# A change to a kernel

A Trainium2 kernel in Tile. Each change is traced through the code before it is run; then its result is given, and at the end why.

## The inputs

From the reference program:

~~~python
D_MODEL = 1024
BATCH = 1
SEQ = 256
DEPTH = 2
MLA_HEADS = 8
MLA_NOPE = 64
MLA_ROPE = 32
MLA_V = 64
Q_LORA = 384
KV_LORA = 256
ROPE_BASE = 10000.0
DSA_HEADS = 8
DSA_DIM = 64
IDX_HEADS = 8
IDX_DIM = 32
TOPK_MAX = 256
D_MIX = MLA_HEADS * MLA_V + DSA_HEADS * DSA_DIM
N_EXPERTS = 16
N_GROUPS = 4
EXPERTS_PER_GROUP = N_EXPERTS // N_GROUPS
TOP_K_EXPERTS = 2
GROUP_SCORE_K = 2
D_FF_EXPERT = 512
ALPHA = (2.0 * DEPTH) ** 0.25
BETA = (8.0 * DEPTH) ** -0.25
Q_BLOCK = 128
LN_EPS = 1e-5
RMS_EPS = 1e-6
SPLIT_SIZES = (Q_LORA, KV_LORA, MLA_ROPE, DSA_HEADS * DSA_DIM, DSA_DIM, DSA_DIM,
               IDX_HEADS * IDX_DIM, IDX_DIM, IDX_HEADS)
SPLIT_POINTS = tuple(int(v) for v in np.cumsum(SPLIT_SIZES)[:-1])
IN_COLS = int(sum(SPLIT_SIZES))
DSA_V_START = int(sum(SPLIT_SIZES[:5]))
N_A_LAYERS = DEPTH // 2
N_B_LAYERS = DEPTH - N_A_LAYERS
HG_HEADS = 8
HG_DIM = D_MODEL // HG_HEADS
HG_CHUNK = 32
SW_Q_HEADS = 16
SW_KV_HEADS = 4
SW_WINDOW = 128
REL_BUCKETS = 32
def setup_inputs(seed=0):
    out = dict(first_inputs(seed))
    for name, value in second_inputs(seed + 1).items():
        if name != "x":
            out[name + "_2"] = value
    return out
def setup_inputs(seed=0):
    import zlib
    import numpy as np
    out = dict(_drawn_inputs(seed))
    spreads = {}
    factors = {'q_norm_g': 8.0,
     'kv_norm_g': 8.0,
     'router_bias': 3.987,
     'hgrn_lb_logits_2': 4.801,
     'hgrn_gnorm_w_2': 30.892,
     'swa_sinks_2': 24.175,
     'rel_bias_2': 4.093,
     'ffn_conv_b_2': 8.0}
    for name, (base, spread) in spreads.items():
        noise = np.random.default_rng([zlib.crc32(name.encode()), seed]).standard_normal(out[name].shape)
        drawn = base * np.exp(spread * noise) if base else spread * noise
        out[name] = __import__('jax').numpy.asarray(drawn.astype(out[name].dtype))
    for name, factor in factors.items():
        out[name] = (out[name] * factor).astype(out[name].dtype)
    return out
~~~

## The kernel

This version passes the check below. Parts that the changes do not touch are left out, as marked.

~~~python
from contextlib import ExitStack
import ml_dtypes
import numpy as np
import concourse.bass as bass
import concourse.tile as tile
from concourse import mybir
from concourse._compat import with_exitstack
F32 = mybir.dt.float32
F32R = mybir.dt.float32r
BF = mybir.dt.bfloat16
U32 = mybir.dt.uint32
I32 = mybir.dt.int32
# ... lines 13 to 15 left out
D = 1024
T = 256
KD = D // 128
ALPHA = 4.0 ** 0.25
LN_EPS = 1e-5
RMS_EPS = 1e-6
# ... lines 22 to 29 stand in the diff
    c[:, C_ID:C_ID + 128] = np.eye(128)
    c[:, C_MGT:C_MGT + 128] = r[None, :] > r[:, None]
# ... lines 32 to 34 left out
    for b in range(2):
        ang = (np.arange(128, dtype=np.float32) + 128 * b)[:, None] * inv[None, :]
        o = C_ROPE + b * 48
# ... lines 38 to 57 stand in the diff
    lb = 16 + (np.log(d / np.float32(16)) / np.float32(np.log(8.0)) * 16).astype(np.int32)
    bk = np.where(u < 16, u, np.minimum(lb, 31))
# ... lines 60 to 65 left out
    def k(s, k, t=slice(None)):
        return s.t[k // 4][:, k % 4, t]
class Whole:
    def __init__(s, tile):
        s.t = tile
    def k(s, k, t=slice(None)):
# ... lines 72 to 78 stand in the diff
        s.cp = e(tc.tile_pool(name="cp", bufs=1))
        s.ring = e(tc.tile_pool(name="ring", bufs=s.RING))
        s.ring2, s.turn = None, -1
        s.after = []
        s.st = e(tc.tile_pool(name="st", bufs=1))
        s.dr = e(tc.tile_pool(name="dr", bufs=1, space=bass.MemoryType.DRAM))
        s.ps = e(tc.tile_pool(name="ps", bufs=4, space=bass.MemoryType.PSUM))
        s.consts()
    def pa(s, name="pa"):
# ... lines 88 to 93 stand in the diff
            s.turn += 1
            if s.turn % (s.RING + s.RING2) >= s.RING:
                pool = s.ring2
        return pool.tile([128, 2048], F32, tag="raw", name="raw")
    def raw3(s, k, n, src):
        v = s.raw()[:, :k * n].rearrange("p (k n) -> p k n", k=k)
        s.tc.keep_in_program_order(s.nc.sync.dma_start(v, src))
        return v
# ... lines 102 to 106 left out
    def split(s, h, l, src, g=None):
        nc = s.nc
        with ExitStack() as es:
# ... lines 110 to 114 left out
            else:
                nc.scalar.activation(h, src, AF.Copy, scale=g)
# ... lines 117 to 127 stand in the diff
            for i, (x, w) in enumerate(((xh, H), (xh, L), (xl, H))):
                n = H.shape[1]
# ... lines 130 to 132 left out
    def tr(s, out, in_):
        k = in_.shape[0]
        return s.nc.tensor.transpose(out, in_, s.ident[:k, :k])
# ... lines 136 to 138 left out
    def consts(s):
        nc, A = s.nc, s.A
        s.xn = s.st.tile([128, 2, D], F32, name="xn")
# ... lines 142 to 145 left out
        s.c = c
# ... lines 147 to 152 stand in the diff
        s.mgtb = s.cp.tile([128, 128], BF, name="mgtb")
        nc.vector.tensor_copy(s.mgtb, s.mgt)
        s.eps = s.cp.tile([128, 2], F32, name="eps")
        nc.vector.memset(s.eps[:, 0:1], LN_EPS)
# ... lines 157 to 182 stand in the diff
        keep(nc.vector.tensor_tensor(s.rwhl[:, :, 16:32], rw, h.bitcast(F32), op=ALU.subtract))
    def late_consts(s):
        nc, A = s.nc, s.A
# ... lines 186 to 188 left out
        row = t[:88, 0:512].rearrange("p (l i c) -> p l i c", l=2, i=2)
        oh, rbt, rvec = t[:33, 512:896], t[:33, 896:912], t[:16, 1024:1408]
        v.memset(rbt, NEG / 8.0)
# ... lines 192 to 202 stand in the diff
        v.tensor_copy(s.conv, p[:, :352].rearrange("p (l a k) -> p l a k", l=2, a=4))
        p = s.pb()
# ... lines 205 to 216 left out
        pv = p.rearrange("p (a t) -> p a t", a=4)
# ... lines 218 to 220 left out
        s.nc.vector.tensor_tensor(l, pv, h.bitcast(F32), op=ALU.subtract)
    def xT(s):
        s.xh, s.xl = s.new_xT()
# ... lines 224 to 226 left out
    def load_gb(s, pool, g, b, tag="gb"):
        gb = pool.tile([128, 2, D], F32, tag=tag, name="gb")
# ... lines 229 to 254 stand in the diff
            else:
                nc.sync.dma_start(out[b * 128:(b + 1) * 128, sl], s.xn[:, b, sl])
        s.after = [()] + [(sq.ins, last.ins)] * 4
    def rms(s, p, n, pool):
        nc = s.nc
        m = pool.tile([128, 4], F32, tag="rms", name="rms", bufs=4)
        j = pool.tile([128, 384], F32, tag="rmsn", name="rmsj", bufs=2)
        nc.scalar.activation(j[:, :n], p, AF.Square, accum_out=m[:, 0:1])
        nc.scalar.activation(m[:, 1:2], m[:, 0:1], AF.Sqrt, scale=1.0 / n, bias=s.eps[:, 1:2])
        nc.vector.reciprocal(m[:, 2:3], m[:, 1:2])
        return m[:, 2:3]
    def rope(s, dst, p, b, H, pool):
        nc = s.nc
        o = C_ROPE + b * 48
        bc = lambda c0: s.c[:, None, o + c0:o + c0 + 16].to_broadcast([128, H, 16])
        t = pool.tile([128, 4, 2, 32], F32, tag="ropet", name="ropet", bufs=2)
        a, w = t[:, :H, 0], t[:, :H, 1]
        x1, x2 = p[:, :, 0:16], p[:, :, 16:32]
        nc.vector.tensor_tensor(a[:, :, 0:16], x1, bc(0), op=ALU.mult)
        nc.vector.tensor_tensor(a[:, :, 16:32], x2, bc(0), op=ALU.mult)
        nc.vector.tensor_tensor(w[:, :, 0:16], x2, bc(16), op=ALU.mult)
        nc.vector.tensor_tensor(w[:, :, 16:32], x1, bc(32), op=ALU.mult)
        nc.vector.tensor_tensor(dst, a, w, op=ALU.add)
    def attn_probs(s, score, scale, pool, bias=None, sink=None):
        nc = s.nc
        sm = pool.tile([128, 4, 8], F32, tag="sm", name="sm", bufs=3)
        mx, nm, su, rc = sm[:, 0], sm[:, 1], sm[:, 2], sm[:, 3]
        pp = {}
        for b in range(2):
# ... lines 284 to 290 left out
            for e in range(2):
# ... lines 292 to 294 left out
                    src = pool.tile([128, 2, S], F32, tag=f"lg{b}", name="lg", bufs=2)
# ... lines 296 to 313 left out
                for a in range(2):
                    nc.vector.tensor_scalar(pn[:, a], pn[:, a], rc[:, o + a:o + a + 1], None, op0=ALU.mult)
                    pp[b, 2 * a + e] = pn[:, a]
# ... lines 317 to 340 stand in the diff
        xh, xl = s.xh, s.xl
        w = A["w_in"][li].rearrange("(k p) c -> p k c", p=128)
# ... lines 343 to 350 stand in the diff
            nc.sync.dma_start(rm[:, :, 0:128], w[:, :, 1184:1312])
# ... lines 352 to 355 left out
            for k0 in range(0, 8, 2):
                H, L = s.hl(2, 392)
                s.split(H[:, :, 0:256], L[:, :, 0:256], rkv[:, k0:k0 + 2])
                s.split(H[:, :, 256:392], L[:, :, 256:392], rm[:, k0:k0 + 2, 64:200])
                units.append((k0, H, L))
            pk = [s.pa("pk") for _ in range(2)]
# ... lines 362 to 383 stand in the diff
                for kk0 in range(0, 4, 2):
                    H, L = s.hl(2, 384)
                    s.split(H, L, rqa[:, kk0:kk0 + 2])
                    units.append((k0 + kk0, H, L))
            pq = [s.pa("pq") for _ in range(2)]
            qah = mp.tile([128, 3, T], F32R, name="qah")
# ... lines 390 to 395 stand in the diff
                nc.scalar.activation(n, pq[b][:, :384], AF.Copy, scale=r)
                s.tr_hl(n, 3, qah[:, :, b * 128:(b + 1) * 128], qal[:, :, b * 128:(b + 1) * 128])
            pr = s.pb("pr")
# ... lines 399 to 408 stand in the diff
                    q = slice(32 * r, 32 * r + 32)
# ... lines 410 to 417 left out
            H, L = s.hl(2, 512)
            for k in range(2):
                s.split(H[:, k], L[:, k], ru[:, 0, k], kg(k))
            for cb in range(4):
# ... lines 422 to 424 left out
                nc.scalar.activation(kT[0:64, 2 * cb], p[0:64, :T], AF.Copy)
                v.tensor_copy(kT[0:64, 2 * cb + 1], p[64:128, :T])
# ... lines 427 to 433 stand in the diff
                nc.scalar.activation(V[:, b], p, AF.Copy)
            mh, ml = s.new_xT()
            def index_scores(b):
                S = 128 * (b + 1)
                acc = mp.tile([128, S], F32, tag=f"acc{b}", name="acc")
                for r in range(4):
                    p = s.pb("px")
                    pv = p[:, :2 * S].rearrange("p (a s) -> p a s", a=2)
                    for a in range(2):
                        s.mm(pv[:, a], iqT[:, a, b * 128:(b + 1) * 128], ikT[:, r, :S], True, True)
                    rv = mp.tile([128, 2, S], F32, tag=f"p{b}", name="rel", bufs=4)
                    nc.scalar.activation(rv, pv, AF.Relu, scale=32.0 ** -0.5)
                    for a in range(2):
                        h = r + 4 * a
                        if r == 0 and a == 0:
                            v.tensor_scalar(acc, rv[:, a], iw[:, b, h:h + 1], 0.0, op0=ALU.mult, op1=ALU.add)
                        else:
                            v.scalar_tensor_tensor(acc, rv[:, a], iw[:, b, h:h + 1], acc, op0=ALU.mult, op1=ALU.add)
                dg = slice(b * 128, (b + 1) * 128)
                v.scalar_tensor_tensor(acc[:, dg], s.mgt, NEG, acc[:, dg], op0=ALU.mult, op1=ALU.add)
                return acc
# ... lines 455 to 470 left out
            def q_up(g):
                wq = A["w_q_up"][li].rearrange("(k p) c -> p k c", p=128)
                rq = s.raw3(3, 384, wq[:, :, g * 384:(g + 1) * 384])
                units = []
                for k0, n in ((0, 2), (2, 1)):
                    H, L = s.hl(n, 384)
                    for k in range(n):
# ... lines 478 to 496 stand in the diff
                            lambda: s.mm(pv[:, S - 128:S], s.negI, s.mgtb, False, True)]
                return s.attn_probs(score, 96.0 ** -0.5, mp)
            def mla_out(g, pp):
# ... lines 500 to 527 stand in the diff
                rd = s.raw3(8, 256, w[:, :, 672 + 256 * g:928 + 256 * g])
                for cb in range(2):
                    s.proj_w1(8, rd, xh, xl, cb, lambda _, p: nc.scalar.activation(dqT[g][:, cb], p, AF.Copy))
# ... lines 531 to 537 stand in the diff
            pp2 = dsa_probs(0)
            mla_out(1, pp1)
# ... lines 540 to 548 stand in the diff
            t = slice(tb * 128, (tb + 1) * 128)
            cs = slice(q * 512, (q + 1) * 512)
# ... lines 551 to 554 left out
        for k0 in range(0, nk, 2):
            r = s.raw3(2, D, wv[:, k0:k0 + 2])
            for kk in range(2):
                H, L = s.hl(1, D)
# ... lines 559 to 568 left out
        for tb in range(2):
            for q in range(2):
# ... lines 571 to 576 stand in the diff
            s.tr(p[:, j * 128:(j + 1) * 128], n[:, j * 128:(j + 1) * 128])
# ... lines 578 to 589 stand in the diff
        n = src.shape[2]
        H, L = s.hl(8, 128)
        f = lambda t: t.rearrange("p k (r n) -> p k r n", r=rep)
        s.split(f(H), f(L), src[:, :, None, :].to_broadcast([128, 8, rep, n]))
        p = s.pb()
# ... lines 595 to 607 stand in the diff
        s.after = []
        R = mp.tile([128, 10, 32], F32, name="R")
        aff, bi, va, t0, ov, ga, wk, sel = (R[:, i].rearrange("p (b e) -> p b e", b=2) for i in range(8))
# ... lines 611 to 613 left out
        m8 = R[:, 9].rearrange("p (a b k) -> p a b k", a=2, b=2)
        gs = mp.tile([128, 3, 2, 8], F32, name="gsc")
# ... lines 616 to 626 stand in the diff
        v.tensor_tensor(pr[:, :, :, 0:3], g[:, :, :, 0:3], g[:, :, :, 1:4], op=ALU.add)
        v.tensor_tensor(pr[:, :, :, 3:5], g[:, :, :, 0:2], g[:, :, :, 2:4], op=ALU.add)
# ... lines 629 to 643 left out
        v.tensor_tensor(selb, wk, va, op=ALU.not_equal)
        v.tensor_tensor(sel, wk, va, op=ALU.not_equal)
        pk = s.pb("prk")
# ... lines 647 to 654 left out
        v.tensor_tensor(ga, sel, aff, op=ALU.mult)
# ... lines 656 to 666 left out
        nc, A = s.nc, s.A
# ... lines 668 to 703 left out
    def moe(s, li):
# ... lines 705 to 723 stand in the diff
                es_ = slice(4 * g, 4 * g + 4)
                P = mp.tile([128, 2, 4, 64], F32R, tag="P", name="P")
# ... lines 726 to 778 left out
            def down(p, ac):
# ... lines 780 to 786 stand in the diff
                for k0 in (0, 2):
                    r = [s.raw3(2, D, wv[e][:, k0:k0 + 2]) for e in range(2)]
                    for kk in range(2):
                        k = k0 + kk
                        for dh in range(2):
                            for e in range(2):
                                s.mm(po[dh][e * 64:(e + 1) * 64], aT[:, k, e], r[e][:, kk, dh * 512:(dh + 1) * 512],
                                     k == 0, k == 3)
                oh, ol = (s.st.tile([128, 2, 512], F32R, tag=n, name=n, bufs=3) for n in ("xh", "xl"))
# ... lines 796 to 805 stand in the diff
            def combine(p, oh, ol):
                for b in range(2):
                    for dh in range(2):
                        py = s.pb("py")
                        spread(p, b, dh, py, oh, ol)
                        add(b, dh, py)
            acs, os_ = {}, {}
            gen = slots(0)
            for p in range(8):
# ... lines 815 to 821 left out
                if p == 1:
                    s.overflow(li, ga, ov, rs, cnt)
# ... lines 824 to 841 stand in the diff
        v = nc.vector
# ... lines 843 to 870 stand in the diff
                        st[nm] = hp.tile([128, 2, T], F32, tag=nm, name=nm, bufs=2)
                if i == 2:
                    st["q"] = s.raw3(8, 256, w[:, :, 256 * j:256 * (j + 1)])
                Q, K, F = st["Q"], st["K"], st["F"]
                def ev_f(cb, p):
                    h = 2 * j + cb
                    nc.scalar.activation(F[:, cb], p, AF.Sigmoid)
                    v.tensor_scalar(F[:, cb], F[:, cb], lb[:, 5, h:h + 1], lb[:, 0, h:h + 1],
                                    op0=ALU.mult, op1=ALU.add)
                    v.tensor_scalar(K[:, cb], F[:, cb], -1.0, 1.0, op0=ALU.mult, op1=ALU.add)
# ... lines 881 to 887 stand in the diff
                    for b in range(2):
# ... lines 889 to 891 left out
            def levels(j, st):
                Q, K, F = st["Q"], st["K"], st["F"]
# ... lines 894 to 900 stand in the diff
                Tt = hp.tile([128, 2, T], F32, tag="Tt", name="Tt", bufs=2)
                for i in range(7):
                    c = 1 << i
                    pv = score(Q, K, s.pa("pl"))
# ... lines 905 to 922 left out
            def val(c0, evac, gen):
                units = []
                for k0 in range(0, 8, 4):
                    r = s.raw3(4, 512, w[:, k0:k0 + 4, c0:c0 + 512])
                    for kk0 in range(0, 4, 2):
                        H, L = s.hl(2, 512)
# ... lines 929 to 936 left out
            none = iter(())
# ... lines 938 to 950 stand in the diff
                    g = G[:, b, 512 * q:512 * q + 512]
# ... lines 952 to 958 left out
            for b in range(2):
                for q in range(2):
                    p = s.pa("pho")
                    for hh in range(4):
# ... lines 963 to 965 left out
                        if b:
# ... lines 967 to 973 stand in the diff
            mh, ml = s.new_xT()
# ... lines 975 to 987 left out
    def ffn(s, li, out=None):
        nc, A = s.nc, s.A
        v = nc.vector
        NB = 22
# ... lines 992 to 999 stand in the diff
            gl = fp.tile([128, NB, T], F32R, name="gl")
# ... lines 1001 to 1023 left out
    def swa(s):
        nc, A = s.nc, s.A
# ... lines 1026 to 1033 stand in the diff
            rd = s.rd
            bt = sp.tile([128, 16, T], F32, name="bt")
            nc.gpsimd.dma_start(bt, bass.AP(tensor=rd.tensor, offset=rd.offset, ap=[[1, 128], [384, 16], [1, T]]))
            gb = s.load_gb(sp, A["ln_mix_g_2"][1], A["ln_mix_b_2"][1])
# ... lines 1038 to 1040 left out
            for k0 in range(0, 8, 4):
                r = s.raw3(4, 512, wkv[:, k0:k0 + 4])
                for kk0 in range(0, 4, 2):
                    H, L = s.hl(2, 512)
# ... lines 1045 to 1047 left out
            V = sp.tile([128, 2, T], F32, name="V")
            kT = sp.tile([128, 4, T], F32, name="kT")
# ... lines 1050 to 1068 left out
            for g in range(4):
                r = s.raw3(8, 256, wq[:, :, 256 * g:256 * (g + 1)])
                qT = sp.tile([128, 2, T], F32, tag="qT", name="qT", bufs=2)
# ... lines 1072 to 1075 left out
                pp = s.attn_probs(score, 64.0 ** -0.5, sp, bias=lambda j, S: bt[:, 4 * g + j, :S],
                                  sink=sink[:, 4 * g:4 * g + 4])
                if prev is not None:
                    s.attn_out(prev, lambda j, sb: V[:, sb, (g - 1) * 64:g * 64], mh, ml, 2 * g - 2, sp, rev=True)
# ... lines 1080 to 1087 stand in the diff
        "ffn_w_in_2", "ffn_conv_w_2", "ffn_conv_b_2", "ffn_w_out_2", "ln_mix_g_2", "ln_mix_b_2", "ln_ffn_g_2",
        "ln_ffn_b_2"]
# ... lines 1090 to 1092 left out
    for li in range(2):
# ... lines 1094 to 1099 left out
def kernel(**inputs):
# ... lines 1101 to 1106 left out
    A = {k: nc.dram_tensor("in_" + k, a.shape, mybir.dt.from_np(a.dtype), kind="ExternalInput").ap()
# ... lines 1108 to 1113 left out
~~~

## The check

Each version is built for the chip and then run in the instruction-level simulator with its race detector on. The run must end, and the outputs must be finite and agree with the reference within bounds. A version can fail by a data race, a semaphore race, a deadlock, NaN or inf, wrong values, a read of memory that it has not written, or a refusal by the build. The simulator fills memory that was never written with NaN and refuses most reads of bytes that still belong to an earlier tile. Tile gives a tile its slot at its first write; tiles of one tag take their slots in the order in which the code first writes them, while other ready work may be reordered; a deadlock over slots is found when the kernel is built. The race detector takes semaphore waits and drains, with what follows from them, as order. Queue order serves between TensorE's matmuls and transposes, except in the row-tile case below; on another engine it does not order a compute instruction's write after an earlier compute instruction's read, whatever the distance. It also counts as data races, when nothing orders them, two engines on one PSUM bank and 32-partition quadrant, reads included; two matmuls from different row tiles of one tiling mode into one bank and quadrant; and two Pool instructions in which different Q7 cores both read or both write the same 16 partitions, the cores being counted from each operand's start partition. A wait on an engine's compute instruction covers its earlier compute instructions. Most reads of SBUF or PSUM bytes last written under another tensor's name are refused, padding included.

## Change 1, to the kernel above

~~~diff
--- before.py
+++ after.py
@@ -22,8 +22,8 @@
 NEG = -1e30
 BIG_NEG = -3e38
 N_KEEP = 64
-C_ID, C_MGT, C_IOTA, C_ROPE, C_J = 0, 128, 256, 320, 416
-C_N = 544
+C_ID, C_MGT, C_IOTA, C_ROPE, C_TWO, C_J = 0, 128, 256, 320, 416, 432
+C_N = 560
 def host_constants():
     c = np.zeros((128, C_N), np.float32)
     r = np.arange(128)
@@ -38,20 +38,21 @@
         c[:, o:o + 16] = np.cos(ang)
         c[:, o + 16:o + 32] = -np.sin(ang)
         c[:, o + 32:o + 48] = np.sin(ang)
+    c[:32, C_TWO:C_TWO + 16] = np.tile(np.eye(16), (2, 1))
     c[:, C_J:C_J + 128] = np.eye(128)[::-1]
-    al = np.zeros((2, 8 * 256 + 256), ml_dtypes.bfloat16)
+    al = np.zeros((4, 2, 768), ml_dtypes.bfloat16)
     for h in range(8):
-        s = 8.0 * 2.0 ** -(h + 1)
-        al[0, h * 256:(h + 1) * 256] = s
-        al[1, h * 256:(h + 1) * 256] = -s * np.arange(256)
-    al[0, 2048:] = np.arange(256)
-    al[1, 2048:] = 1.0
-    m = np.zeros((128, 8, 128), np.uint32)
+        sl = 8.0 * 2.0 ** -(h + 1)
+        i, o = 2 * (h % 2) + h % 4 // 2, h // 4 * 256
+        al[i, 0, o:o + 256] = sl
+        al[i, 1, o:o + 256] = -sl * np.arange(256)
+    al[:, 0, 512:] = np.arange(256)
+    al[:, 1, 512:] = 1.0
+    m = np.zeros((128, 7, 128), np.uint32)
     for i in range(7):
         cc = 1 << i
         bl = r // cc
         m[:, i] = (bl[:, None] % 2 == 0) & (bl[None, :] == bl[:, None] + 1)
-    m[:, 7] = np.eye(128)
     u = np.arange(384) - 127
     oh = np.zeros((33, 384), np.float32)
     d = np.maximum(u, 1).astype(np.float32)
@@ -72,7 +73,7 @@
         return s.t[:, k, t]
 class Net:
     RING = 8
-    RING2 = 7
+    RING2 = 8
     def __init__(s, ctx, tc, A, dump=None):
         s.ctx, s.tc, s.nc, s.A, s.dump = ctx, tc, tc.nc, A, dump or {}
         e = ctx.enter_context
@@ -88,6 +89,8 @@
         return s.ps.tile([128, 512], F32, tag="pa", name=name)
     def pb(s, name="pb"):
         return s.ps.tile([128, 512], F32, tag="pb", name=name)
+    def pool(s, name, bufs=1):
+        return s.tc.tile_pool(name=name, bufs=bufs, reuse_waits="tile")
     def raw(s):
         pool = s.ring
         if s.ring2 is not None:
@@ -117,11 +120,12 @@
                 nc.vector.scalar_tensor_tensor(l, src, g, h.bitcast(F32), op0=ALU.mult, op1=ALU.subtract)
     def mm(s, out, lhsT, rhs, start, stop):
         s.nc.tensor.matmul(out, lhsT, rhs, start=start, stop=stop, skip_group_check=True)
-    def mm_w(s, out, H, L, xh, xl):
+    def mm_w(s, out, H, L, xh, xl, gen=iter(())):
         n = H.shape[1]
         for i, (w, x) in enumerate(((H, xh), (L, xh), (H, xl))):
             for k in range(n):
                 s.mm(out, w[:, k], x.k(k), i == 0 and k == 0, i == 2 and k == n - 1)
+            next(gen, None)
     def mm_t(s, out, b, xh, xl, units):
         t = slice(b * 128, (b + 1) * 128)
         for j, (k0, H, L) in enumerate(units):
@@ -147,6 +151,7 @@
         s.ident = c[:, C_ID:C_ID + 128]
         s.mgt = c[:, C_MGT:C_MGT + 128]
         s.iota = c[:, C_IOTA:C_IOTA + 64]
+        s.two = c[:32, C_TWO:C_TWO + 16]
         s.xT()
         s.negI = s.cp.tile([128, 128], BF, name="negI")
         nc.vector.tensor_scalar(s.negI, s.ident, NEG, None, op0=ALU.mult)
@@ -157,26 +162,29 @@
         nc.vector.memset(s.eps[:, 1:2], RMS_EPS)
     def more_consts(s):
         nc, A = s.nc, s.A
-        s.alb = s.cp.tile([66, 8 * 256 + 256], BF, name="alb")
-        for e in range(2):
-            nc.gpsimd.dma_start(s.alb[64 * e:64 * e + 2], A["alib"])
+        s.alb = s.cp.tile([98, 768], BF, name="alb")
+        for i in range(4):
+            nc.gpsimd.dma_start(s.alb[32 * i:32 * i + 2], A["alib"][i])
         s.oneb = s.cp.tile([128, 128], BF, name="oneb")
         nc.vector.memset(s.oneb, 1.0)
         s.rb = s.cp.tile([128, 16], F32, name="rb")
         v = A["router_bias"]
         nc.gpsimd.dma_start(s.rb, bass.AP(tensor=v.tensor, offset=v.offset, ap=[[0, 128], [1, 16]]))
         s.col = s.cp.tile([128, 32], F32, name="col")
-        rows = s.cp.tile([32, 128], F32, name="rows")
+        t = s.raw()
+        rows, rw = t[:32, 0:128], t[:, 128:256].rearrange("p (k e) -> p k e", k=8)
         nc.gpsimd.dma_start(rows[0:6], A["q_norm_g"].rearrange("l (k p) -> (l k) p", p=128))
         nc.gpsimd.dma_start(rows[6:10], A["kv_norm_g"].rearrange("l (k p) -> (l k) p", p=128))
         nc.gpsimd.dma_start(rows[10:26], A["hgrn_lb_logits_2"].rearrange("l (k p) -> (l k) p", p=128))
         nc.gpsimd.dma_start(rows[26:27], A["hgrn_gnorm_w_2"])
+        nc.gpsimd.dma_start(rw, A["router_w"].rearrange("(k p) e -> p k e", p=128))
+        return rows, rw
+    def columns(s, rows, rw):
+        nc = s.nc
         p = s.pb()
         keep = s.tc.keep_in_program_order
         keep(s.tr(p[:, :27], rows[:27]))
         keep(nc.vector.tensor_copy(s.col[:, :27], p[:, :27]))
-        rw = s.cp.tile([128, 8, 16], F32, name="rw")
-        nc.gpsimd.dma_start(rw, A["router_w"].rearrange("(k p) e -> p k e", p=128))
         s.rwhl = s.cp.tile([128, 8, 32], F32R, name="rwhl")
         h = s.rwhl[:, :, 0:16]
         keep(nc.scalar.activation(h, rw, AF.Copy))
@@ -192,11 +200,11 @@
         for li in range(2):
             cw = A["ffn_conv_w_2"][li].rearrange("w (k p) -> (w k) p", p=128)
             cb = A["ffn_conv_b_2"][li].rearrange("(k p) -> k p", p=128)
-            nc.sync.dma_start(row[:, li, 0], cw[0:88])
-            nc.sync.dma_start(row[0:44, li, 1], cw[88:132])
-            nc.sync.dma_start(row[44:88, li, 1], cb)
-        nc.sync.dma_start(oh, A["boh"])
-        nc.sync.dma_start(rbt[:32], A["rel_bias_2"])
+            nc.gpsimd.dma_start(row[:, li, 0], cw[0:88])
+            nc.gpsimd.dma_start(row[0:44, li, 1], cw[88:132])
+            nc.gpsimd.dma_start(row[44:88, li, 1], cb)
+        nc.gpsimd.dma_start(oh, A["boh"])
+        nc.gpsimd.dma_start(rbt[:32], A["rel_bias_2"])
         p = s.pb()
         for i in range(4):
             s.tr(p[:, i * 88:(i + 1) * 88], row[:, i // 2, i % 2])
@@ -229,26 +237,26 @@
         for i, v in ((0, g), (1, b)):
             s.nc.gpsimd.dma_start(gb[:, i], bass.AP(tensor=v.tensor, offset=v.offset, ap=[[0, 128], [1, D]]))
         return gb
-    def ln_block(s, y, b, gb, out=None):
+    def ln_block(s, y, b, gb, out=None, added=False):
         nc = s.nc
         v = nc.vector
-        res = s.st.tile([128, D], F32, tag="res", name="res", bufs=1) if y else s.xn[:, b]
+        res = s.xn[:, b]
         st = s.st.tile([128, 2, 6], F32, tag="bst", name="bst", bufs=2)
         mv = s.st.tile([128, 4], F32, tag="mv", name="mv", bufs=2)
         for q in range(2):
             sl = slice(q * 512, (q + 1) * 512)
-            if y:
-                v.scalar_tensor_tensor(res[:, sl], s.xn[:, b, sl], ALPHA, y[q], op0=ALU.mult, op1=ALU.add)
-            v.bn_stats(st[:, q], res[:, sl])
+            if not added:
+                v.scalar_tensor_tensor(res[:, sl], res[:, sl], ALPHA, y[q], op0=ALU.mult, op1=ALU.add)
+            v.bn_stats(st[:, q], y[q] if added else res[:, sl])
         v.bn_aggr(mv[:, 0:2], st)
         sq = nc.scalar.activation(mv[:, 2:3], mv[:, 1:2], AF.Sqrt, bias=s.eps[:, 0:1])
         for q in range(2):
             sl = slice(q * 512, (q + 1) * 512)
-            v.scalar_tensor_tensor(s.xn[:, b, sl], res[:, sl], mv[:, 0:1], gb[:, 0, sl],
+            v.scalar_tensor_tensor(res[:, sl], y[q] if added else res[:, sl], mv[:, 0:1], gb[:, 0, sl],
                                    op0=ALU.subtract, op1=ALU.mult)
             if not q:
                 v.reciprocal(mv[:, 3:4], mv[:, 2:3])
-            last = v.scalar_tensor_tensor(s.xn[:, b, sl], s.xn[:, b, sl], mv[:, 3:4], gb[:, 1, sl],
+            last = v.scalar_tensor_tensor(res[:, sl], res[:, sl], mv[:, 3:4], gb[:, 1, sl],
                                           op0=ALU.mult, op1=ALU.add)
             if out is None:
                 s.xT_part(s.xn[:, b], b, q)
@@ -317,24 +325,35 @@
         return pp
     def attn_out(s, pp, v, mh, ml, chunk0, pool, rev=False):
         nc = s.nc
-        for jp in range(2):
-            po = s.pb("po")
-            for e in range(2):
-                j = 2 * jp + e
-                pt = s.pb("ptp")
-                p0, p1 = pp[0, j], pp[1, j]
-                f = (128, 0) if rev else (0, 128)
-                s.tr(pt[:, 0:128], p0)
-                s.tr(pt[:, 128:256], p1[:, f[0]:f[0] + 128])
-                s.tr(pt[:, 256:384], p1[:, f[1]:f[1] + 128])
-                pT = pool.tile([128, 384], F32, tag="pT", name="pT", bufs=2)
+        f = (128, 0) if rev else (0, 128)
+        pTs, po = {}, {}
+        def turn(j):
+            pt = s.pb("ptp")
+            p0, p1 = pp[0, j], pp[1, j]
+            s.tr(pt[:, 0:128], p0)
+            s.tr(pt[:, 128:256], p1[:, f[0]:f[0] + 128])
+            s.tr(pt[:, 256:384], p1[:, f[1]:f[1] + 128])
+            pT = pTs[j] = pool.tile([128, 384], F32, tag="pT", name="pT", bufs=2)
+            if j % 2:
+                nc.scalar.activation(pT, pt[:, :384], AF.Copy)
+            else:
                 nc.vector.tensor_copy(pT, pt[:, :384])
-                o = po[e * 64:(e + 1) * 64]
-                s.mm(o[:, 0:256], v(j, 0), pT[:, 0:256], True, False)
-                s.mm(o[:, 128:256], v(j, 1), pT[:, 256:384], False, True)
-            h, l = mh.k(chunk0 + jp), ml.k(chunk0 + jp)
-            nc.scalar.activation(h, po[:, :256], AF.Copy)
-            nc.vector.tensor_tensor(l, po[:, :256], h.bitcast(F32), op=ALU.subtract)
+        def out(j):
+            jp, e = j // 2, j % 2
+            if not e:
+                po[jp] = s.pb("po")
+            o = po[jp][e * 64:(e + 1) * 64]
+            s.mm(o[:, 0:256], v(j, 0), pTs[j][:, 0:256], True, False)
+            s.mm(o[:, 128:256], v(j, 1), pTs[j][:, 256:384], False, True)
+            if e:
+                h, l = mh.k(chunk0 + jp), ml.k(chunk0 + jp)
+                nc.scalar.activation(h, po[jp][:, :256], AF.Copy)
+                nc.vector.tensor_tensor(l, po[jp][:, :256], h.bitcast(F32), op=ALU.subtract)
+        turn(0)
+        for j in range(4):
+            if j < 3:
+                turn(j + 1)
+            out(j)
     def mixer(s, li):
         nc, A = s.nc, s.A
         v = nc.vector
@@ -343,8 +362,11 @@
         qg = lambda k: s.col[:, 3 * li + k:3 * li + k + 1]
         kg = lambda k: s.col[:, 6 + 2 * li + k:7 + 2 * li + k]
         with ExitStack() as es:
-            mp = es.enter_context(s.tc.tile_pool(name="mp", bufs=1))
-            s.ws = es.enter_context(s.tc.tile_pool(name="ws", bufs=4))
+            mp = es.enter_context(s.pool("mp"))
+            s.ws = es.enter_context(s.pool("ws", 4))
+            ikT = mp.tile([128, 4, T], F32, name="ikT")
+            V = mp.tile([128, 2, 512], F32, name="V")
+            kT = mp.tile([96, 8, T], F32, tag="kT", name="kT")
             rkv = s.raw().rearrange("p (k n) -> p k n", k=8)
             nc.sync.dma_start(rkv[:, 0:2], w[:, 0:2, 384:640])
             rm = s.raw()[:, :1600].rearrange("p (k n) -> p k n", k=8)
@@ -362,22 +384,7 @@
             for b in range(2):
                 s.mm_t(pk[b][:, :392], b, xh, xl, units)
             if li == 0:
-                s.more_consts()
-            iw = mp.tile([128, 2, 8], F32, name="iw")
-            dv = mp.tile([128, 2, 64], F32, name="dv")
-            ckh = mp.tile([128, 2, T], F32R, name="ckh")
-            ckl = mp.tile([128, 2, T], F32R, name="ckl")
-            kT = mp.tile([96, 8, T], F32, tag="kT", name="kT")
-            krn = mp.tile([128, 2, 32], F32, name="krn")
-            for b in range(2):
-                p = pk[b]
-                r = s.rms(p[:, 0:256], 256, mp)
-                n = mp.tile([128, 384], F32, tag="rmsn", name="rmsn", bufs=2)
-                nc.scalar.activation(n[:, :256], p[:, 0:256], AF.Copy, scale=r)
-                s.tr_hl(n, 2, ckh[:, :, b * 128:(b + 1) * 128], ckl[:, :, b * 128:(b + 1) * 128])
-                v.tensor_scalar(iw[:, b], p[:, 384:392], 8.0 ** -0.5, None, op0=ALU.mult)
-                v.tensor_copy(dv[:, b], p[:, 256:320])
-                s.rope(krn[:, b:b + 1], p[:, 320:352].rearrange("p (h d) -> p h d", h=1), b, 1, mp)
+                rows = s.more_consts()
             units = []
             for k0 in range(0, 8, 4):
                 rqa = s.raw3(4, 384, w[:, k0:k0 + 4, 0:384])
@@ -390,6 +397,25 @@
             qal = mp.tile([128, 3, T], F32R, name="qal")
             for b in range(2):
                 s.mm_t(pq[b][:, :384], b, xh, xl, units)
+            if li == 0:
+                s.columns(*rows)
+            iw = mp.tile([128, 2, 8], F32, name="iw")
+            dv = mp.tile([128, 2, 64], F32, name="dv")
+            ckh = mp.tile([128, 2, T], F32R, name="ckh")
+            ckl = mp.tile([128, 2, T], F32R, name="ckl")
+            krn = mp.tile([128, 2, 32], F32, name="krn")
+            for b in range(2):
+                p = pk[b]
+                r = s.rms(p[:, 0:256], 256, mp)
+                n = mp.tile([128, 384], F32, tag="rmsn", name="rmsn", bufs=2)
+                nc.scalar.activation(n[:, :256], p[:, 0:256], AF.Copy, scale=r)
+                s.tr_hl(n, 2, ckh[:, :, b * 128:(b + 1) * 128], ckl[:, :, b * 128:(b + 1) * 128])
+                v.tensor_scalar(iw[:, b], p[:, 384:392], 8.0 ** -0.5, None, op0=ALU.mult)
+                v.tensor_copy(dv[:, b], p[:, 256:320])
+                s.rope(krn[:, b:b + 1], p[:, 320:352].rearrange("p (h d) -> p h d", h=1), b, 1, mp)
+            riq = s.raw3(8, 256, w[:, :, 1312:1568])
+            iqT = mp.tile([128, 2, T], F32, tag="tq", name="iqT", bufs=2)
+            s.proj_w(8, riq, xh, xl, 2, lambda cb, p: nc.scalar.activation(iqT[:, cb], p, AF.Copy))
             for b in range(2):
                 r = s.rms(pq[b][:, :384], 384, mp)
                 n = mp.tile([128, 384], F32, tag="rmsn", name="rmsn", bufs=2)
@@ -399,10 +425,6 @@
             for b in range(2):
                 s.tr(pr[0:32, b * 128:(b + 1) * 128], krn[:, b])
             v.tensor_copy(kT[64:96], pr[0:32, None, :T].to_broadcast([32, 8, T]))
-            riq = s.raw3(8, 256, w[:, :, 1312:1568])
-            iqT = mp.tile([128, 2, T], F32, tag="tq", name="iqT", bufs=2)
-            s.proj_w(8, riq, xh, xl, 2, lambda cb, p: nc.scalar.activation(iqT[:, cb], p, AF.Copy))
-            ikT = mp.tile([128, 4, T], F32, name="ikT")
             nc.gpsimd.memset(ikT, 0.0)
             def ev_ik(p):
                 for r in range(4):
@@ -427,7 +449,6 @@
             H, L = s.hl(2, 512)
             for k in range(2):
                 s.split(H[:, k], L[:, k], ru[:, 1, k], kg(k))
-            V = mp.tile([128, 2, 512], F32, name="V")
             for b in range(2):
                 p = s.pb()
                 s.mm_t(p, b, Whole(ckh), Whole(ckl), [(0, H, L)])
@@ -478,19 +499,23 @@
                         s.split(H[:, k], L[:, k], rq[:, k0 + k], qg(k0 + k))
                     units.append((k0, H, L))
                 qT = mp.tile([96, 4, T], F32, tag="qT", name="qT", bufs=2)
+                qns = []
                 for b in range(2):
                     p = s.pb()
-                    t = slice(b * 128, (b + 1) * 128)
                     s.mm_t(p[:, :384], b, Whole(qah), Whole(qal), units)
                     pv = p[:, :384].rearrange("p (h d) -> p h d", h=4)
                     qn = mp.tile([128, 4, 96], F32, tag="rmsn", name="qn", bufs=2)
                     nc.scalar.activation(qn[:, :, 0:64], pv[:, :, 0:64], AF.Copy)
                     s.rope(qn[:, :, 64:96], pv[:, :, 64:96], b, 4, mp)
+                    qns.append(qn)
+                return qT, qns
+            def q_turn(qT, qns):
+                for b in range(2):
+                    t = slice(b * 128, (b + 1) * 128)
                     pt = s.pb("ptq")
                     for h in range(4):
-                        s.tr(pt[:96, h * 128:(h + 1) * 128], qn[:, h])
+                        s.tr(pt[:96, h * 128:(h + 1) * 128], qns[b][:, h])
                     nc.scalar.activation(qT[:, :, t], pt[:96].rearrange("p (h t) -> p h t", h=4), AF.Copy)
-                return qT
             def mla_probs(g, qT):
                 def score(j, b, pv, S):
                     return [lambda: s.mm(pv, qT[:, j, b * 128:(b + 1) * 128], kT[:, 4 * g + j, :S], True, False),
@@ -500,28 +525,32 @@
                 s.attn_out(pp, lambda j, sb: V[:, sb, (4 * g + j) * 64:(4 * g + j + 1) * 64], mh, ml, 2 * g, mp)
             def dsa_probs(g):
                 def score(j, b, pv, S):
-                    h, r = 4 * g + j, (j % 2) * 64
-                    al = s.alb[r:r + 2]
+                    r = (j % 2) * 64
+                    o = r + j // 2 * 32
+                    al = s.alb[o:o + 2]
                     return [lambda: s.mm(pv, s.negI, masks[b], True, False),
                             lambda: s.mm(pv, dqT[g][r:r + 64, j // 2, b * 128:(b + 1) * 128], dkT[r:r + 64, :S],
                                          False, False),
-                            lambda: s.mm(pv, al[:, h * 256 + b * 128:h * 256 + (b + 1) * 128], al[:, 2048:2048 + S],
+                            lambda: s.mm(pv, al[:, g * 256 + b * 128:g * 256 + (b + 1) * 128], al[:, 512:512 + S],
                                          False, True)]
                 return s.attn_probs(score, 64.0 ** -0.5, mp)
             masks = {}
-            qT0 = q_up(0)
+            q0 = q_up(0)
             if li == 0:
                 s.late_consts()
-            accs = [index_scores(b) for b in range(2)]
+            accs = [index_scores(0)]
+            q_turn(*q0)
+            accs.append(index_scores(1))
             sel = [select_rounds(b, accs[b]) for b in range(2)]
             def rounds(n):
                 for _ in range(n):
                     for g in sel:
                         next(g, None)
-            pp0 = mla_probs(0, qT0)
-            qT1 = q_up(1)
+            q1 = q_up(1)
+            pp0 = mla_probs(0, q0[0])
             dkT = mp.tile([128, T], F32, name="dkT")
             s.proj_rep(rm[:, :, 0:64], 2, lambda p: nc.scalar.activation(dkT, p, AF.Copy))
+            q_turn(*q1)
             dqT = {}
             def dq(g):
                 dqT[g] = mp.tile([128, 2, T], F32, tag="tq", name="dqT", bufs=2)
@@ -531,7 +560,7 @@
                     rounds(2)
             dq(0)
             mla_out(0, pp0)
-            pp1 = mla_probs(1, qT1)
+            pp1 = mla_probs(1, q1[0])
             dq(1)
             rounds(8)
             gb = s.load_gb(mp, A["ln1_g"][li], A["ln1_b"][li], "kT")
@@ -540,9 +569,10 @@
             pp3 = dsa_probs(1)
             s.attn_out(pp2, lambda j, sb: dv[:, sb], mh, ml, 4, mp)
             s.attn_out(pp3, lambda j, sb: dv[:, sb], mh, ml, 6, mp)
-            s.down(mh, ml, A["w_o"][li], 8, gb)
-    def down(s, mh, ml, w, nk, gb, col=None, out=None, hold=4, start=0, y=None):
-        y = y or [[s.pa("y") for _ in range(2)] for _ in range(2)]
+            s.lg = []
+            s.down(mh, ml, A["w_o"][li], 8, gb, after0=lambda: s.lg.append(s.logits(0)))
+    def down(s, mh, ml, w, nk, gb, col=None, out=None, hold=4, after0=None):
+        y = [[s.pa("y") for _ in range(2)] for _ in range(2)]
         wv = w.rearrange("(k p) c -> p k c", p=128)
         late = []
         def mul(k, tb, q, H, L):
@@ -571,6 +601,8 @@
                 for k, H, L in late:
                     mul(k, tb, q, H, L)
             s.ln_block(y[tb], tb, gb, out)
+            if after0 and tb == 0:
+                after0()
     def tr_hl(s, n, nch, h, l):
         p = s.pb("ptn")
         for j in range(nch):
@@ -578,12 +610,12 @@
         pv = p[:, :nch * 128].rearrange("p (a t) -> p a t", a=nch)
         s.nc.scalar.activation(h, pv, AF.Copy)
         s.nc.vector.tensor_tensor(l, pv, h.bitcast(F32), op=ALU.subtract)
-    def proj_w(s, nk, r, xh, xl, ncb, evac):
+    def proj_w(s, nk, r, xh, xl, ncb, evac, gen=iter(())):
         for cb in range(ncb):
             H, L = s.hl(nk, 128)
             s.split(H, L, r[:, :, cb * 128:(cb + 1) * 128])
             p = s.pb()
-            s.mm_w(p[:, :T], H, L, xh, xl)
+            s.mm_w(p[:, :T], H, L, xh, xl, gen)
             evac(cb, p[:, :T])
     def proj_rep(s, src, rep, evac):
         nc = s.nc
@@ -595,13 +627,15 @@
         s.mm_w(p[:, :T], H, L, s.xh, s.xl)
         evac(p[:, :T])
     def logits(s, b):
-        p = s.pb("plt")[:, :32]
+        p = s.pb("plt")[:32, :128]
         t = slice(b * 128, (b + 1) * 128)
         for k in range(8):
-            s.mm(p, s.xh.k(k, t), s.rwhl[:, k], k == 0, False)
+            s.mm(p, s.rwhl[:, k], s.xh.k(k, t), k == 0, False)
         for k in range(8):
-            s.mm(p[:, :16], s.xl.k(k, t), s.rwhl[:, k, 0:16], False, k == 7)
-        return p
+            s.mm(p[:16], s.rwhl[:, k, 0:16], s.xl.k(k, t), False, k == 7)
+        lg = s.st.tile([32, 128], F32, tag="lg", name="lg", bufs=2)
+        s.nc.vector.tensor_copy(lg, p)
+        return lg
     def router(s, mp):
         nc = s.nc
         v = nc.vector
@@ -616,11 +650,12 @@
         sm = mp.tile([128, 3, 2], F32, name="sm")
         v.memset(pick, -BIG_NEG)
         v.memset(gs[:, 0], BIG_NEG)
+        s.tc.keep_in_program_order(nc.scalar.activation(sm[:, 0], s.eps, AF.Sigmoid))
+        s.lg.append(s.logits(1))
+        p = s.pb("psg")
         for b in range(2):
-            p = s.logits(b)
-            nc.scalar.activation(t0[:, b], p[:, 16:32], AF.Copy)
-            v.tensor_tensor(va[:, b], p[:, 0:16], t0[:, b], op=ALU.add)
-        nc.scalar.activation(aff, va, AF.Sigmoid)
+            s.mm(p[:, b * 16:(b + 1) * 16], s.lg[b], s.two, True, True)
+        nc.scalar.activation(R[:, 0], p[:, :32], AF.Sigmoid)
         v.tensor_tensor(bi, aff, s.rb[:, None, :].to_broadcast([128, 2, 16]), op=ALU.add)
         pr = mp.tile([128, 2, 4, 6], F32, name="pr")
         g = b4(bi)
@@ -705,19 +740,20 @@
         nc, A = s.nc, s.A
         v = nc.vector
         with ExitStack() as es:
-            mp = es.enter_context(s.tc.tile_pool(name="mo", bufs=1))
+            mp = es.enter_context(s.pool("mo"))
             xnh = mp.tile([128, 2, D], F32R, tag="xnh", name="xnh")
             xnl = mp.tile([128, 2, D], F32R, name="xnl")
-            s.ring2 = es.enter_context(s.tc.tile_pool(name="ring2", bufs=s.RING2))
+            s.ring2 = es.enter_context(s.pool("ring2", s.RING2))
             s.turn = -1
+            keep = s.tc.keep_in_program_order
+            for b in range(2):
+                nc.scalar.activation(xnh[:, b], s.xn[:, b], AF.Copy)
+                keep(nc.gpsimd.tensor_tensor(xnl[:, b], s.xn[:, b], xnh[:, b].bitcast(F32), op=ALU.subtract))
+            for b in range(2):
+                keep(nc.gpsimd.tensor_scalar(s.xn[:, b], s.xn[:, b], ALPHA, None, op0=ALU.mult))
             ga, ov, rs, cnt = s.router(mp)
-            for b in range(2):
-                nc.scalar.activation(xnh[:, b], s.xn[:, b], AF.Copy)
-                nc.gpsimd.tensor_tensor(xnl[:, b], s.xn[:, b], xnh[:, b].bitcast(F32), op=ALU.subtract)
-            for b in range(2):
-                nc.gpsimd.tensor_scalar(s.xn[:, b], s.xn[:, b], ALPHA, None, op0=ALU.mult)
             mp2 = mp
-            mp = es.enter_context(s.tc.tile_pool(name="mo2", bufs=1))
+            mp = es.enter_context(s.pool("mo2"))
             gs = mp.tile([128, 8], F32, name="gs")
             xTe, PT = {}, {}
             def slots(g):
@@ -780,7 +816,7 @@
                 pt = s.pb("pat")
                 for c in range(4):
                     s.tr(pt[:, c * 128:(c + 1) * 128], ac[:, c * 128:(c + 1) * 128])
-                aT = mp.tile([128, 4, 2, 64], F32, tag="aT", name="aT", bufs=2)
+                aT = mp.tile([128, 4, 2, 64], F32, tag="aT", name="aT")
                 v.tensor_copy(aT, pt.rearrange("p (c e s) -> p c e s", c=4, e=2))
                 wv = [A["w_down"][li, 2 * p + e].rearrange("(k p) d -> p k d", p=128) for e in range(2)]
                 po = [s.pb("pdn") for _ in range(2)]
@@ -796,10 +832,10 @@
                 for dh in range(2):
                     s.split(oh[:, dh], ol[:, dh], po[dh])
                 return oh, ol
-            def spread(p, b, dh, py, oh, ol):
+            def spread(p, b, dh, py, oh, ol, first=True, last=False):
                 lhsT = PT[p // 2][:, p % 2, b * 128:(b + 1) * 128]
-                s.mm(py, lhsT, oh[:, dh], True, False)
-                s.mm(py, lhsT, ol[:, dh], False, True)
+                s.mm(py, lhsT, oh[:, dh], first, False)
+                s.mm(py, lhsT, ol[:, dh], False, last or first)
             def add(b, dh, py):
                 x = s.xn[:, b, dh * 512:(dh + 1) * 512]
                 v.tensor_tensor(x, x, py, op=ALU.add)
@@ -824,18 +860,18 @@
                 if p >= 1:
                     os_[p - 1] = down(p - 1, acs.pop(p - 1))
             gb = s.load_gb(mp2, A["ln2_g"][li], A["ln2_b"][li], "xnh")
-            os_[7] = down(7, acs.pop(7))
-            combine(6, *os_.pop(6))
+            py = [[s.pa("py") for _ in range(2)] for _ in range(2)]
+            for b in range(2):
+                for dh in range(2):
+                    s.mm(py[b][dh], s.ident, s.xn[:, b, dh * 512:(dh + 1) * 512], True, False)
+                    spread(6, b, dh, py[b][dh], *os_[6], False)
+            o = down(7, acs.pop(7))
             s.xh, s.xl = s.new_xT()
-            o = os_.pop(7)
-            py = [[s.pa("py") for _ in range(2)] for _ in range(2)]
             for b in range(2):
                 for dh in range(2):
-                    spread(7, b, dh, py[b][dh], *o)
-            for b in range(2):
-                for dh in range(2):
-                    add(b, dh, py[b][dh])
-                s.ln_block(None, b, gb)
+                    spread(7, b, dh, py[b][dh], *o, False, True)
+            for b in range(2):
+                s.ln_block(py[b], b, gb, added=True)
             s.ring2 = None
     def hgrn(s):
         nc, A = s.nc, s.A
@@ -843,28 +879,16 @@
         w = A["hgrn_w_in_2"][0].rearrange("(k p) c -> p k c", p=128)
         xh, xl = s.xh, s.xl
         with ExitStack() as es:
-            hp = es.enter_context(s.tc.tile_pool(name="hg", bufs=1))
-            s.ws = es.enter_context(s.tc.tile_pool(name="ws", bufs=4))
-            lv = hp.tile([128, 8, 128], U32, name="lv")
+            hp = es.enter_context(s.pool("hg"))
+            s.ws = es.enter_context(s.pool("ws", 4))
+            lv = hp.tile([128, 7, 128], U32, name="lv")
             nc.gpsimd.dma_start(lv, A["lvl"])
             gb = s.load_gb(hp, A["ln_mix_g_2"][0], A["ln_mix_b_2"][0])
-            lvf = hp.tile([128, 128], F32, name="lvf")
-            v.tensor_copy(lvf, lv[:, 7])
-            lb = hp.tile([128, 6, 8], F32, name="lb")
-            a, b = s.col[:, 10:18], s.col[:, 18:26]
-            v.tensor_tensor(lb[:, 0], a, b, op=ALU.max)
-            v.tensor_tensor(lb[:, 1], a, lb[:, 0], op=ALU.subtract)
-            v.tensor_tensor(lb[:, 2], b, lb[:, 0], op=ALU.subtract)
-            nc.scalar.activation(lb[:, 1:3], lb[:, 1:3], AF.Exp)
-            v.tensor_tensor(lb[:, 3], lb[:, 1], lb[:, 2], op=ALU.add)
-            v.reciprocal(lb[:, 4], lb[:, 3])
-            v.tensor_tensor(lb[:, 0], lb[:, 1], lb[:, 4], op=ALU.mult)
-            v.tensor_scalar(lb[:, 5], lb[:, 0], -1.0, 1.0, op0=ALU.mult, op1=ALU.add)
             V = hp.tile([128, 2, D], F32, name="V")
             G = hp.tile([128, 2, D], F32, name="G")
             ST = hp.tile([128, 8, 2, 128], F32, name="ST")
             SX = hp.tile([128, 8, 128], F32, name="SX")
-            def block(j, i, st):
+            def block(j, i, st, gen):
                 if i == 0:
                     st["f"] = s.raw3(8, 256, w[:, :, D + 256 * j:D + 256 * (j + 1)])
                     for nm in ("Q", "K", "F"):
@@ -881,7 +905,7 @@
                 def ev_q(cb, p):
                     nc.scalar.activation(Q[:, cb], p, AF.Sigmoid)
                     v.tensor_tensor(Q[:, cb], Q[:, cb], p, op=ALU.mult)
-                s.proj_w1(8, st["f" if i < 2 else "q"], xh, xl, i % 2, ev_f if i < 2 else ev_q)
+                s.proj_w1(8, st["f" if i < 2 else "q"], xh, xl, i % 2, ev_f if i < 2 else ev_q, gen)
             def score(Q, K, p):
                 pv = p.rearrange("p (h b t) -> p h b t", h=2, b=2)
                 for h in range(2):
@@ -894,7 +918,7 @@
                 so = ST[:, 2 * j:2 * j + 2].rearrange("p h b t -> p (h b) t")
                 bc = lambda m: m[:, None, :].to_broadcast([128, 4, 128])
                 pv = score(Q, K, s.pa("pl"))
-                v.tensor_tensor(so, pv, bc(lvf), op=ALU.mult)
+                v.tensor_tensor(so, pv, bc(s.ident), op=ALU.mult)
                 nc.gpsimd.tensor_tensor(Q, Q, F, op=ALU.mult)
                 yield
                 src, n = F.rearrange("p h t -> p (h t)"), 512
@@ -938,13 +962,21 @@
             for q in range(2):
                 val(2 * D + 512 * q, lambda b, p: nc.scalar.activation(V[:, b, 512 * q:512 * q + 512], p, AF.Copy),
                     none)
+            lb = hp.tile([128, 6, 8], F32, name="lb")
+            a, b = s.col[:, 10:18], s.col[:, 18:26]
+            v.tensor_tensor(lb[:, 0], a, b, op=ALU.max)
+            v.tensor_tensor(lb[:, 1], a, lb[:, 0], op=ALU.subtract)
+            v.tensor_tensor(lb[:, 2], b, lb[:, 0], op=ALU.subtract)
+            nc.scalar.activation(lb[:, 1:3], lb[:, 1:3], AF.Exp)
+            v.tensor_tensor(lb[:, 3], lb[:, 1], lb[:, 2], op=ALU.add)
+            v.reciprocal(lb[:, 4], lb[:, 3])
+            v.tensor_tensor(lb[:, 0], lb[:, 1], lb[:, 4], op=ALU.mult)
+            v.tensor_scalar(lb[:, 5], lb[:, 0], -1.0, 1.0, op0=ALU.mult, op1=ALU.add)
             gen = none
             for j in range(4):
                 st = {}
                 for i in range(4):
-                    block(j, i, st)
-                    for _ in range(3):
-                        next(gen, None)
+                    block(j, i, st, gen)
                 gen = levels(j, st)
             for q in range(2):
                 def ev(b, p):
@@ -967,7 +999,7 @@
                             s.mm(o, SX[:, h], V[:, 0, cs], True, False)
                         s.mm(o, ST[:, h, b], V[:, b, cs], not b, True)
                     po[b, q] = p
-                    sq = s.st.tile([128, D], F32, tag="res", name="sq", bufs=1)[:, :512]
+                    sq = hp.tile([128, 512], F32, tag="sq", name="sq")
                     nc.scalar.activation(sq, p, AF.Square)
                     o = (2 * b + q) * 4
                     v.tensor_reduce(ms[:, 0, o:o + 4], sq.rearrange("p (h d) -> p h d", h=4), axis=AX.X, op=ALU.add)
@@ -992,8 +1024,8 @@
         w = A["ffn_w_in_2"][li].rearrange("(k p) c -> p k c", p=128)
         xh, xl = s.xh, s.xl
         with ExitStack() as es:
-            fp = es.enter_context(s.tc.tile_pool(name="ff", bufs=1))
-            s.ws = es.enter_context(s.tc.tile_pool(name="ws", bufs=4))
+            fp = es.enter_context(s.pool("ff"))
+            s.ws = es.enter_context(s.pool("ws", 4))
             cc = s.conv[:, li]
             gb = s.load_gb(fp, A["ln_ffn_g_2"][li], A["ln_ffn_b_2"][li])
             gh = fp.tile([128, NB, T], F32R, name="gh")
@@ -1026,8 +1058,8 @@
         v = nc.vector
         xh, xl = s.xh, s.xl
         with ExitStack() as es:
-            sp = es.enter_context(s.tc.tile_pool(name="sw", bufs=1))
-            s.ws = es.enter_context(s.tc.tile_pool(name="ws", bufs=4))
+            sp = es.enter_context(s.pool("sw"))
+            s.ws = es.enter_context(s.pool("ws", 4))
             sink = sp.tile([128, 16], F32, name="sink")
             sv = A["swa_sinks_2"]
             nc.gpsimd.dma_start(sink, bass.AP(tensor=sv.tensor, offset=sv.offset, ap=[[0, 128], [1, 16]]))
@@ -1080,8 +1112,8 @@
                 prev = pp
             s.attn_out(prev, lambda j, sb: V[:, sb, 192:256], mh, ml, 6, sp, rev=True)
             s.down(mh, ml, A["swa_w_out_2"][0], 8, gb)
-    def proj_w1(s, nk, r, xh, xl, cb, evac):
-        s.proj_w(nk, r[:, :, cb * 128:(cb + 1) * 128], xh, xl, 1, lambda _, p: evac(cb, p))
+    def proj_w1(s, nk, r, xh, xl, cb, evac, gen=iter(())):
+        s.proj_w(nk, r[:, :, cb * 128:(cb + 1) * 128], xh, xl, 1, lambda _, p: evac(cb, p), gen)
 _INS = ["x", "w_in", "q_norm_g", "w_q_up", "kv_norm_g", "w_uk", "w_uv", "w_o", "ln1_g", "ln1_b", "router_w",
         "router_bias", "w_gate", "w_up", "w_down", "ln2_g", "ln2_b", "hgrn_w_in_2", "hgrn_lb_logits_2",
         "hgrn_gnorm_w_2", "hgrn_w_out_2", "swa_w_q_2", "swa_sinks_2", "swa_w_out_2", "shared_w_kv_2", "rel_bias_2",
~~~

### Trace

1. The hunks in order.
- Constants: `C_TWO` = 416 (16 columns), `C_J` 432, `C_N` 560; `al` becomes [4, 2, 768]; `m` loses level 7.
- `RING2` 7 to 8; `s.pool` adds `reuse_waits="tile"` to all phase pools.
- `mm_w`, `proj_w`, `proj_w1`, `block`: a `gen` stepped after each of three passes.
- `more_consts`: `alb` [98, 768], four DMAs at partitions 0, 32, 64, 96; `rows` and `rw` move into a `raw` tile; `columns` is split off.
- `late_consts`: DMAs move from sync to gpsimd.
- `ln_block`: works in place on `s.xn`; `added` reads `y[q]` from PSUM.
- `attn_out`: `turn` and `out` pipelined; tags `pb`, `pT` (bufs 2).
- `mixer`: `ikT`, `V`, `kT` declared early; the `pk` evacuation moves after the `pq` matmuls; `riq` moves up; `q_turn` is split from `q_up`; tags `rmsn`, `qT`, `tq`.
- `dsa_probs`: new ALiBi indices.
- `down`: `after0`; `logits` transposed to [32, 128], tile `lg` (bufs 2); `router` adds a `two` matmul and a Sigmoid on `s.eps`.
- `moe`: split and ALPHA scale moved before `router`; `aT` bufs 1; the tail accumulates in four `pa` banks.
- `hgrn`: `s.ident` replaces `lvf`; `lb` moves down; `sq` gets its own tile.

2. ALiBi values. Host: `i = 2*(h%2) + h%4//2`, `o = h//4*256`. Device, with h = 4g+j: partition `(j%2)*64 + j//2*32`, column `g*256`. j=0 gives i=0, partition 0; j=1 gives i=2, partition 64; j=2 gives i=1, partition 32; j=3 gives i=3, partition 96. Each equals 32i, and columns 512:768 hold positions for every i. The values agree.

3. ALiBi row tiles. The three matmuls of `score` write one `pv`:
- `s.mm(pv, s.negI, masks[b], True, False)` has K=128.
- The `dqT` matmul has K=64 at row r.
- The `al` matmul has K=2 at row o.

Before the change o equalled r, 0 or 64. Now j=0 and j=2 use rows 0 and 32 for `al`, and j=1 and j=3 use 64 and 96. The Trainium skill, "TensorE: Matmul & The Clock Gate", says the row position follows the operand's start partition, at 0/32/64/96, so 96 is legal. It also says K=32 matmuls at distinct row groups run concurrently.

4. Which heads share a bank? The printed lines of `attn_probs` include `for b in range(2)`, `for e in range(2)`, `lg` of shape [128, 2, S], and `pp[b, 2 * a + e] = pn[:, a]`. For one (b, e), the pair a = 0, 1 is therefore j = e and j = e+2, held as [128, 2, S]. With S = 256 that is 512 fp32, exactly one bank. The grouping by parity keeps the K=64 matmuls of a pair on the same r. The PSUM allocation and the issue loop (in lines 284 to 290) are left out.

5. If the pair shares one bank, run e=0: a=0 has `al` at rows 0:2 and a=1 has `al` at rows 32:34. Both are K=2 operands, so the same tiling mode, in different row tiles, writing all 128 partitions of the same bank. For e=1 the rows are 64 and 96. The check counts two matmuls from different row tiles of one tiling mode into one bank and quadrant as a race, and queue order does not serve across row tiles. The Trainium skill, "PSUM — Partial Sum Buffer", says a different address in the same bank and quadrant still collides.

6. What could order them? A semaphore wait on TensorE between the two `al` matmuls would. They write disjoint halves (`pv` for a=0 and a=1). The matmuls of a=1 that may sit between them (`negI`, `dqT`) wait on DVE or ACT producers, not on a TensorE instruction that follows the first `al` matmul. A chain through queue order is conceivable: `al`(row 0), then the K=128 `negI` matmul, then `al`(row 32). The check's rule does not say whether such a chain counts. `score` returns a list of lambdas, which permits issuing step by step across a, placing the two `al` matmuls next to each other. In the old code both used row r, and the conflict could not arise. The suspicion stays open.

7. `raw` slots. In layer 0 the order of `raw` tiles is: `rkv`, `rm`, `t`, two `rqa`, `riq`, `ru`, and so on, with 8 slots. `rm` lives until `proj_rep` for `dkT`. After `rm` come `t`, `rqa` ×2, `riq`, `ru`, `rq`(0), the `late_consts` tile and `rq`(1), which is 8 tiles. `rkv` and `t` are released early, by the splits and by `columns`, and slots come from the free pool. `rows[:27]` and `rw` are fully written by DMA before `columns` reads them. No wait cycle forms here.

8. `rmsn` (bufs 2). `q_up(0)` writes two `qn`, both held until `q_turn(*q0)`. Between them run `late_consts` and `index_scores(0)`, which use `pb`, `acc` and `p0`, not `rmsn`. `q_up(1)` follows `q_turn(*q0)`. Between it and `q_turn(*q1)` come `mla_probs` (tag `sm`, probabilities) and `proj_rep`. The second `qT` takes the second slot. In the `rms` loops, `rmsj` frees after its Square, before `n` needs the slot. The counts fit.

9. `pa` (4 slots). `pk` ×2 and `pq` ×2 are live together, filling all four; `columns`, `tr_hl` and `proj_w` use `pb`. In the `moe` tail, `py` ×4 holds `pa` while `down(7)` uses `pat` and `pdn` ×2, all `pb`. `xh` (bufs 3) holds `os_[6]`, released by the spreads before `new_xT`, and `o`. The old code held the same set, and here the spreads for 6 precede `down(7)` in program order.

10. `attn_out`. `pT`(0) and `pT`(1) fill both slots; `turn(2)` follows `out(0)`, which frees the first. At most `pt`, `pt` and `po` are live in `pb`. `out(1)` starts on partitions 64:128, other quadrants than `out(0)`, so its start flag leaves `out(0)` intact.

11. `logits`. The result is [32, 128]: rows 0:16 get hi·xh plus hi·xl, rows 16:32 get lo·xh. The start flag clears the bits on quadrant 0 and the matmul's write sets them, so the `p[:16]` matmuls accumulate. `s.two` stacks two 16×16 identities, so `lg.T @ two` adds both halves into [128, 16] per b. Each b is a closed group, and its data survive the next start. `R[:, 0]` is `aff` in (b e) order. `after0` runs after `ln_block` of tb 0 has written `xT_part`; the line that renews `s.xh` in `down` is left out.

12. The `moe` tail. The identity matmul seeds each bank with `xn` (already scaled by ALPHA and summed) using start, and the spreads add with `first=False`. `ln_block(added=True)` reads one PSUM tensor per DVE op, with the scalar in SBUF. `router` reads `xh`, not `xn`, so scaling `xn` early changes nothing for it. `sm[:, 0]` is [128, 2], matching `s.eps`.

13. `hgrn`. `block` makes one `mm_w` with three `next` calls, the same count as before, the first two now inside an open `pb` group while `levels` uses `pa`. `lb` is written before the first `ev_f`. `s.ident` equals the old level 7.

14. Space. `ring2` grows by 8 KiB. Against that, `res` drops 4 KiB, `alb` 3 KiB, `rows` and `rw` 1 KiB and `aT` 2 KiB, while `lg` adds 1 KiB. The net is slightly negative; the total cannot be formed from the printed lines.

15. Weighing. Values, slots and accumulation flags close. The open fault is in steps 5 and 6: `al` matmuls at rows 0/32 and 64/96 into a bank that the printed pairing `2 * a + e` suggests is shared. A space refusal or a side effect of `reuse_waits="tile"` ranks lower. The forecast is a PSUM row-tile data race in `dsa_probs`, with a pass as the main alternative if the two are ordered through the intervening matmuls.

Verdict before the run: it fails with a data race (chance of passing: 40 in 100).

### Result

The version failed with a data race.

~~~text
PsumBankConflict: PSUM bank conflict (core 0): PE WRITE(sc_1091) and the earlier PE WRITE(sc_1091) both use PSUM bank 4, partitions 0-31, and nothing orders them: the earlier instruction is PE instruction #502 and engine PE is only synchronized with PE instructions through #446. PSUM collision: two Tensor Engine matmuls from different row tiles (stationary operands at SBUF partitions 0 and 32, tiling mode 32x128) write the same PSUM bank quadrant (partitions 0-127 and 0-127) without ordering. The PE array runs different row tiles of one tiling mode concurrently; on trn2 this is NRT error 1004 (PSUM_COLLISION) at 4 or more fp32 columns per matmul and silently wrong sums at 1-2 columns.
Prior Instruction I-1097 :  PE Matmult out=[dt.float32@sc_1091_set:[[512, 128], [1, 128]]] in=[dt.bfloat16@alb_203_set+512:[[768, 2], [1, 128]], dt.bfloat16@alb_203_set:[[768, 2], [1, 128]]] start_tensor_calc=False stop_tensor_calc=True tile_size=(32, 128) tile_position=(0, 0) ldweights=False 
Current Instruction I-1103 :  PE Matmult out=[dt.float32@sc_1091_set+128:[[512, 128], [1, 128]]] in=[dt.bfloat16@alb_203_set+25088:[[768, 2], [1, 128]], dt.bfloat16@alb_203_set+24576:[[768, 2], [1, 128]]] start_tensor_calc=False stop_tensor_calc=True tile_size=(32, 128) tile_position=(32, 0) ldweights=False  update:S[PE_49]+=11
  F
~~~

## Trying a fix

Steps 4 to 6 found this: `sc_1091` is the shared bank, whose halves at offsets 0 and 128 belong to j = 0 and j = 2; `alb_203` offset 24576 is 32 × 768. The repair makes g, not `j // 2`, choose the 32-row strip.

~~~diff
--- before.py
+++ after.py
@@ -44,5 +44,5 @@
     for h in range(8):
         sl = 8.0 * 2.0 ** -(h + 1)
-        i, o = 2 * (h % 2) + h % 4 // 2, h // 4 * 256
+        i, o = 2 * (h % 2) + h // 4, h % 4 // 2 * 256
         al[i, 0, o:o + 256] = sl
         al[i, 1, o:o + 256] = -sl * np.arange(256)
@@ -527,10 +527,11 @@
                 def score(j, b, pv, S):
                     r = (j % 2) * 64
-                    o = r + j // 2 * 32
+                    o = r + g * 32
+                    c = j // 2 * 256 + b * 128
                     al = s.alb[o:o + 2]
                     return [lambda: s.mm(pv, s.negI, masks[b], True, False),
                             lambda: s.mm(pv, dqT[g][r:r + 64, j // 2, b * 128:(b + 1) * 128], dkT[r:r + 64, :S],
                                          False, False),
-                            lambda: s.mm(pv, al[:, g * 256 + b * 128:g * 256 + (b + 1) * 128], al[:, 512:512 + S],
+                            lambda: s.mm(pv, al[:, c:c + 128], al[:, 512:512 + S],
                                          False, True)]
                 return s.attn_probs(score, 64.0 ** -0.5, mp)
~~~

For g = 0 both heads of a pair use row 0 or 64, for g = 1 row 32 or 96; columns 0 and 256 hold the two heads. `alb` stays [98, 768], so no space is added. For g = 1 the `dqT` matmul starts at r and `al` at r + 32, but their K of 64 and 2 gives different tiling modes, which the rule exempts. The main risk is a fault in `moe` or `hgrn` that the first one hid. Chance of passing: 77 in 100.

The patched version passed the check.

The pass confirms that a pair sharing a row tile no longer conflicts; the patched version was not run on a chip. The patch cures the fault: both heads of a pair now take their `al` operands from one row tile, with no added wait. It gives up nothing of the change: `alb` stays [98, 768] and all four strips stay in use. The device hunk removes the race; the host hunk moves the rows of `al` to match it.

## Why change 1 failed

The rule that decides the case is in the check: two matmuls from different row tiles of one tiling mode, writing one PSUM bank and quadrant, are a race unless something orders them, and queue order does not serve there. Before the change, `al = s.alb[r:r + 2]` with r set by `j % 2` gave both heads of a pair one row tile; the change's `o = r + j // 2 * 32` gave them two. The Trainium skill, "PSUM — Partial Sum Buffer", reports collisions of two row tiles of one tiling mode on silicon (this version was not run on a chip).

The trace in hindsight. Steps 4 and 5 decided it. Step 5 rested on step 4, which inferred the shared bank from `pp[b, 2 * a + e]` because the allocation was left out; the message settles that. Step 6's doubt is settled as far as order goes: nothing ordered the pair, though the message does not show what lies between the two matmuls. The message does not name the pair at rows 64 and 96. Steps 7, 11 and 14 leaned on left-out lines; the patched version keeps that code with `alb` at the same size and passes, so no second fault shows there.

To carry over. When a change moves a small-K matmul operand to another start partition among 0, 32, 64 and 96, list the matmuls of the same tiling mode that write the same PSUM bank and quadrant. Check that they share a row tile, or that a semaphore wait or a drain orders the later one after the earlier one, since disjoint columns do not separate them.
